# A change to a kernel

A Trainium2 kernel in raw Bass. Each change is traced through the code before it is run; then its result is given, and at the end why.

## The inputs

From the reference program:

~~~python
D_MODEL = 1024
BATCH = 1
SEQ = 512
DEPTH = 2
N_A_LAYERS = DEPTH // 2
N_B_LAYERS = DEPTH - N_A_LAYERS
CONV_WIDTH = 31
N_HEADS = 16
HEAD_DIM = D_MODEL // N_HEADS
D_FF = 4 * D_MODEL
D_PLE = 256
Q_BLOCK = 128
EPS = 1e-6
NEG_BIG = -1e30
DEPTH_2 = 1
LRU_WIDTH = 512
LRU_HEADS = 8
LRU_HEAD_DIM = LRU_WIDTH // LRU_HEADS
LRU_CONV = 4
LRU_C = 8.0
MOBA_HEADS = 8
MOBA_HEAD_DIM = 64
MOBA_WIDTH = MOBA_HEADS * MOBA_HEAD_DIM
MOBA_BLOCK = 256
MOBA_TOPK = 3
MOBA_Q_CHUNK = 16
MEM_LEN = 256
XATTN_HEADS = 4
XATTN_HEAD_DIM = 128
XATTN_WIDTH = XATTN_HEADS * XATTN_HEAD_DIM
N_BRANCH = 3
IN_COLS = 2 * LRU_WIDTH + 3 * MOBA_WIDTH + XATTN_WIDTH + N_BRANCH * D_MODEL
D_FF_2 = 3 * D_MODEL
FFN_CONV = 3
NORM_EPS = 1e-6
_drawn_inputs = setup_inputs
def setup_inputs(seed=0):
    out = dict(first_inputs(seed))
    for name, value in second_inputs(seed + 1).items():
        if name != "x":
            out[name + "_2"] = value
    return out
def setup_inputs(seed=0):
    import zlib
    import numpy as np
    out = dict(_drawn_inputs(seed))
    spreads = {}
    factors = {'mix_norm': 2.74,
     'conv_b_pw1': 5.219,
     'conv_b_dw': 2.767,
     'conv_ln_b': 5.596,
     'kv_norm': 4.45,
     'ple_norm': 8.0,
     'mix_norm_gain_2': 3.655,
     'lru_b_a_2': 29.157,
     'lru_b_x_2': 8.0,
     'mem_norm_gain_2': 8.0,
     'ffn_norm_gain_2': 10.471,
     'ffn_conv_b_2': 29.439,
     'final_norm_gain_2': 22.872,
     'lru_conv_b_2': 3.156}
    for name, (base, spread) in spreads.items():
        noise = np.random.default_rng([zlib.crc32(name.encode()), seed]).standard_normal(out[name].shape)
        drawn = base * np.exp(spread * noise) if base else spread * noise
        out[name] = __import__('jax').numpy.asarray(drawn.astype(out[name].dtype))
    for name, factor in factors.items():
        out[name] = (out[name] * factor).astype(out[name].dtype)
    return out
~~~

## The kernel

This version passes the check below. Parts that the changes do not touch are left out, as marked.

~~~python
from contextlib import ExitStack
import concourse.bass as bass
from concourse import mybir
F32 = mybir.dt.float32
F32R = mybir.dt.float32r
BF16 = mybir.dt.bfloat16
ALU = mybir.AluOpType
ACT = mybir.ActivationFunctionType
AX = mybir.AxisListType
P = 128
S = 512
D = 1024
# ... lines 13 to 72 left out
def build(nc, hbm, out):
# ... lines 74 to 135 left out
    with ExitStack() as ctx:
# ... lines 137 to 492 left out
        def _(pe):
# ... lines 494 to 528 left out
            def slabs_wide(at, x, group):
                bp = Pos(at["blk"] + 4 * group)
                for p in range(2):
# ... lines 532 to 534 left out
                    for t in range(QB):
                        b = bp.slot(4, t) if p else free_bank(bp, t)
                        for k in range(4 * p, 4 * p + 4):
                            X = slice(k % 4 * 256, k % 4 * 256 + 256)
# ... lines 539 to 663 left out
            for k in range(6):
                mean(k)
            slab_xs(Pos(memkv["slab"] + 4), Pos(memkv["blk"] + 4), M, 2)
            mean(6)
            mean(7).then_inc(mean_done, 1)
            def last_values(k0, k1, t=1):
                slab_xs(Pos(memkv["slab"] + 6), Pos(memkv["blk"] + 6), M, t + 1, first=t, k0=k0, k1=k1)
            last_values(0, 8, t=0)
            last_values(0, 2)
            for n, k in enumerate((0, 2, 4)):
                pe.wait_ge(cpair_done, n + 1)
                wide_columns(lsq[k], ms[:, 3], n == 0, False)
                last_values(n + 2, n + 3)
            pe.wait_ge(clast_done, 1)
            wide_columns(lsq[6], ms[:, 3], False, True).then_inc(cvar_done, 1)
            last_values(5, 8)
            spread(1, ln_diag, ms[:, 1])
            keep_busy(10, ms[:, 2], A)
            first_blocks(pw2, B, ln["split"], n=3)
            rest_of(pw2, B, 3, 8)
            def ffn_layer(l, X, H_):
                f = ffn[l]
                src = pw2 if l == 0 else wo
                gemm(f, X, ready=src["split"], hook=lambda: stat(src))
                with pe.Fori(0, 3) as i:
                    for s in range(16):
                        down = s < 8
                        slab_ws(Pos(f["slab"] + 8 + s, 16, i), Pos(f["blk"] + 8 + s, 16, i),
                                H_ if down else X, ready=Pos(f["split"], 8, i) if s == 0 else None)
                for s in range(8):
                    slab_ws(Pos(f["slab"] + 56 + s), Pos(f["blk"] + 56 + s), H_, ready=Pos(f["split"] + 24) if s == 0 else None)
                gemm(gate[l], X, ready=f["split"] + 32, hook=lambda: stat(f))
            ffn_layer(0, A, B)
            def kv_stats():
                stat(gate[0])
                col_stats()
            first_blocks(gq, B, gate[0]["split"], hook=kv_stats)
            rest_of(gq, B, 2, 8)
            pe.wait_ge(lo_done, kvsplit["split"] + 8)
            pe.wait_ge(wf_split, 1)
            for k in range(8):
                for part in (a_hi, a_lo):
                    m = pe.matmul(ms[0:64, 2, :], wf_parts[:, k], part[:, k], start=(k == 0 and part is a_hi), stop=(k == 7), skip_group_check=True)
            m.then_inc(f_stat, 1)
            gemm(gk, A)
            for group in range(2):
                slabs_wide(gv, A, group)
            def head_attention(at, n, queries, keys, values, before):
                t0, N = at["step"], 4 * n
                def S_(i):
                    j, qb = i // 4, ROW_TILE[i % 4]
                    w, bank = (qb + 1) * P, (ms, gp)[i % 2]
                    if i == 1:
                        for c in range(2):
                            wait_evac(pe, before, c)
                    if i >= 2:
                        pe.wait_ge(biased, t0 + 2 * i - 2)
                    for hh in range(2):
                        r = slice(64 * hh, 64 * hh + 64)
                        pe.matmul(bank[:, hh, 0:w], queries[r, j, qb * P:qb * P + P], keys[r, j, 0:w], start=True, stop=False)
                    for hh in range(2):
                        pe.matmul(bank[:, hh, qb * P:w], identb[:], tri[:], start=False, stop=True).then_inc(scored, 1)
                def T_(i):
                    for hh in range(2):
                        s = 2 * i + hh
                        pe.wait_ge(weighted, at["weighted"] + s + 1)
                        if i:
                            pe.wait_ge(pt_copied, at["pt"] + s - 1)
                        for kb in range(ROW_TILE[i % 4] + 1):
                            m = pe.transpose(ms[:, 2 + hh, kb * P:kb * P + P], prob_of[2 * ROW_TILE[i % 4] + hh][:, kb * P:kb * P + P], ident[:])
                        m.then_inc(transposed, 1)
                def V_(i):
                    j, qb = i // 4, ROW_TILE[i % 4]
                    pe.wait_ge(pt_copied, at["pt"] + 2 * i + 2)
                    if i % 4 == 0 and j >= 2:
                        pe.wait_ge(lo_done, at["split"] + j - 1)
                    for kb in range(qb + 1):
                        for hh in range(2):
                            c = j * P + 64 * hh
                            m = pe.matmul(gp[64 * hh:64 * hh + 64, 2 + j % 2, qb * P:qb * P + P], values[:, kb, c:c + 64],
# ... lines 744 to 756 stand in the diff
            def c_stats():
                pe.wait_ge(acc_done, gate[1]["acc"] + 7)
                columns(acc_sq, ms[:, 1])
                pe.wait_ge(fin_acc, 7)
                columns(acc_fin, ms[:, 1, QB:]).then_inc(col_stat, 1)
            first_blocks(gqx, A, fin["split"], n=3, hook=c_stats, hook_k=6)
            spread(2, fin_diag, ms[:, 0])
            rest_of(gqx, A, 3, 4)
            spread(3, var_diag, ms[:, 2])
            def memory_attention():
                at, N = xat, 16
                t0 = at["step"]
                def S_(i):
                    j, t = divmod(i, 4)
                    if t == 0:
                        wait_evac(pe, Pos(gqx["blk"]), j)
                    if i >= 2:
                        pe.wait_ge(exped, t0 + i - 1)
                    pe.matmul(ms[:, i % 2, 0:MEM], qx[:, j, t * P:t * P + P], mk[:, j, :], start=True, stop=True).then_inc(scored, 1)
                def T_(i):
                    pe.wait_ge(weighted, at["weighted"] + i + 1)
                    if i >= 2:
                        pe.wait_ge(pt_copied, at["pt"] + i - 1)
                    for kb in range(2):
                        m = pe.transpose(ms[:, 2 + i % 2, kb * P:kb * P + P], prob[:, i % 4, kb * P:kb * P + P], ident[:])
                    m.then_inc(transposed, 1)
                def V_(i):
                    j, t = divmod(i, 4)
                    if t == 0 and j < 2:
                        wait_evac(pe, Pos(gqx["blk"]), 2 + j)
                    if t == 0 and j >= 2:
                        pe.wait_ge(lo_done, at["split"] + j - 1)
                    pe.wait_ge(pt_copied, at["pt"] + i + 1)
                    for kb in range(2):
                        m = pe.matmul(gp[:, 2 + j % 2, t * P:t * P + P], mv[:, kb, j * P:j * P + P],
                                      probT[i % 4][:, kb * P:kb * P + P], start=(kb == 0), stop=(kb == 1), skip_group_check=True)
                    m.then_inc(pv_done, 1)
                for i in range(N + 4):
                    if i < N:
                        S_(i)
                    if i in (1, N):
                        slab_ws(Pos(gxg["slab"] + i // N), Pos(gxg["blk"] + i // N), A)
                    if 3 <= i < N + 3:
                        T_(i - 3)
                    if i >= 4:
                        V_(i - 4)
            memory_attention()
            def lru_gates(j):
                if j == 0:
                    pe.wait_ge(wg_ready, 64)
                pe.wait_ge(xa_c, 4 * (j + 1))
                if j:
                    pe.wait_ge(l_act, 5 * j - 3)
                    pe.wait_ge(l_moved, 2 * j)
                for hh in range(2):
                    r = slice(64 * hh, 64 * hh + 64)
                    pe.matmul(ms[:, hh, :], wg[r, j], xc[r, j], start=True, stop=True).then_inc(l_gate, 1)
            def branch(n, k0, ysplit, kn, late=4):
                at = br[n]
                for half in range(2):
                    sl, bl = at["slab"] + 6 * half, at["blk"] + 8 * half
                    for s in range(4):
                        if s == late and not half:
                            pe.wait_ge(lo_done, ysplit + kn)
                        slab_ws(Pos(sl + s), Pos(bl + s), A)
                        if n == 2 and s == 1:
                            lru_gates(2 * half)
                    pe.wait_ge(lo_done, ysplit + kn)
                    for s in range(2):
                        slab_ws(Pos(sl + 4 + s), Pos(bl + 4 + 2 * s), B, k0=k0, kk=4)
                        if n == 2 and s == 0:
                            lru_gates(2 * half + 1)
            for c in range(2):
                pe.wait_ge(lo_done, xat["split"] + 3 + c)
                rest_of(gxg, A, 2 + c, 3 + c)
            rest_of(gxg, A, 4, 8)
            branch(2, 4, xat["split"], 4)
            gemm(gqm, A, n_slabs=4)
            gemm(gkm, A, n_slabs=4)
            slabs_wide(gvm, A, 0)
# ... lines 837 to 890 left out
        def _(act):
# ... lines 892 to 1080 left out
            def up_hi(pos, fu, H_, k):
                next_w(pos)
                act.wait_ge(full, fu.at(k + 1))
                act.activation(H_[0][:, k], U[:, k % 2], ACT.Copy).then_inc(hi_done, 1)
            def last_norm_parts(c):
                if c == 0:
                    act.wait_ge(fin_gain_done, 1)
                if c >= 3:
                    act.wait_ge(fin_acc, c - 2)
                dst = acc_fin[:] if c == 0 else U[:, c % 2]
                act.activation(dst, h[:, c], ACT.Square, scale=col("final1", c)).then_inc(fin_sq, 1)
                act.activation(a_hi[:, c], h[:, c], ACT.Copy, scale=fin_gain[:, c:c + 1]).then_inc(hi_done, 1)
            def ffn_layer(l, X, H_):
                f = ffn[l]
                fu = f["full"]
                acc_high(pw2 if l == 0 else wo)
                for k in range(8):
                    if k == 0:
                        finish_norm(pw2 if l == 0 else wo)
                    up_hi(Pos(f["slab"] + k), Pos(fu), H_, k)
                with act.Fori(0, 3) as i:
                    for s in range(8):
                        next_w(Pos(f["slab"] + 8 + s, 16, i))
                    for k in range(8):
                        up_hi(Pos(f["slab"] + 16 + k, 16, i), Pos(fu + 8, 8, i), H_, k)
                for k in range(8):
                    next_of(f, 56 + k)
                    prep(k, X, "ple%d" % l, f, lambda: wait_evac(act, Pos(f["blk"] + 56), k))
                g = gate[l]
                acc_high(f)
                for c in range(9):
                    if c < 8:
                        next_of(g, c)
                        if c == 0:
                            finish_norm(f)
                        wait_evac(act, Pos(g["blk"]), c)
                        act.activation(ms[:, 2 + c % 2], T[:, c % 2], ACT.Sigmoid).then_inc(sg_done, 1)
                    if c >= 1:
                        act.wait_ge(hg_done, g["hg"] + c)
                        if l == 0:
                            prep(c - 1, B, "mix1", g, lambda: None)
                        else:
                            square(c - 1, g)
                            last_norm_parts(c - 1)
            ffn_layer(0, A, B)
            act.wait_ge(blk_done, gate[0]["blk"] + 8)
            acc_high(gate[0])
            for s in range(8):
                next_of(gq, s)
                if s == 0:
                    finish_norm(gate[0])
                    finish_col(0)
                for k in range(2 * s, min(2 * s + 2, 8)):
                    act.activation(a_hi[:, k], h[:, k], ACT.Copy, scale=col("kv", k)).then_inc(hi_done, 1)
                if s == 4:
                    act.wait_ge(wf_ready, 16)
                    act.wait_ge(wf_zero, 1)
                    act.activation(wf_parts[:, :, 0:16], wf[:], ACT.Copy).then_inc(wf_hi_done, 1)
            for s in range(8):
                next_of(gk, s)
                if s == 0:
                    act.wait_ge(f_v, 2)
                    act.activation(T[0:16, 2], T[0:16, 1], ACT.Exp, scale=-1.0).then_inc(f_exp, 1)
            for s in range(4):
                next_of(gv, 2 * s)
                next_of(gv, 2 * s + 1)
            def head_attention(at, X, k0, n):
                t0, N = at["step"], 4 * n
                def E_(s):
                    w = (ROW_TILE[s // 2 % 4] + 1) * P
                    act.wait_ge(biased, t0 + s + 1)
                    p = prob_of[2 * ROW_TILE[s // 2 % 4] + s % 2][:, 0:w]
                    act.activation(p, p, ACT.Exp, scale=-1.0, bias=nmax[:, s % 8:s % 8 + 1], accum_out=rsum[:, s % 8:s % 8 + 1]
                                   ).then_inc(exped, 1)
                def C_(s):
                    w = (ROW_TILE[s // 2 % 4] + 1) * P
                    act.wait_ge(transposed, t0 + s + 1)
                    if s >= 4:
                        act.wait_ge(pv_done, at["pv"] + s // 2 - 1)
                    act.activation(probT[s % 4][:, 0:w], ms[:, 2 + s % 2, 0:w], ACT.Copy).then_inc(pt_copied, 1)
# ... lines 1161 to 1174 stand in the diff
            act.wait_ge(sp_chain, 1)
            act.activation(sp[:, 1], sp[:, 0], ACT.Exp, scale=-1.0).then_inc(sp_e, 1)
            ffn_layer(1, B, A)
            next_of(gqx, 0)
            act.wait_ge(col_var, 2)
            root_of(2, colv2[:], 2.0 ** 20)
            diagonal(2, fin_diag)
            act.activation(rcol[:], colv2[:], ACT.Sqrt).then_inc(col_done, 1)
            root_of(3, colv[:], 2.0 ** 20)
            diagonal(3, var_diag)
            for s in range(1, 4):
                next_of(gqx, s)
            def memory_attention():
                at, N = xat, 16
                t0 = at["step"]
                def E_(i):
                    r = i % 4
                    act.wait_ge(biased, t0 + i + 1)
                    act.activation(prob[:, r, 0:MEM], ms[:, i % 2, 0:MEM], ACT.Exp, bias=nmax[:, r:r + 1],
                                   accum_out=rsum[:, r:r + 1]).then_inc(exped, 1)
                def C_(i):
                    act.wait_ge(transposed, t0 + i + 1)
                    if i >= 4:
                        act.wait_ge(pv_done, at["pv"] + i - 3)
                    act.activation(probT[i % 4][:, 0:MEM], ms[:, 2 + i % 2, 0:MEM], ACT.Copy).then_inc(pt_copied, 1)
                def H_(j):
                    act.wait_ge(pv_done, at["pv"] + 4 * (j + 1))
                    act.activation(b_hi[:, 4 + j], gp[:, 2 + j % 2], ACT.Copy).then_inc(hi_done, 1)
                for i in range(N + 3):
                    if i >= 3:
                        C_(i - 3)
                    if i < N:
                        E_(i)
                    if i >= 8 and i % 4 == 0:
                        H_(i // 4 - 2)
                    if i in (9, 13):
                        next_of(gxg, i // 4 - 2)
                H_(3)
            memory_attention()
            def branch(n):
                at = br[n]
                for half in range(2):
                    bp = Pos(at["blk"] + 8 * half)
                    for s in range(6):
                        next_of(at, 6 * half + s)
                        if s < 4:
                            wait_evac(act, bp, s)
                            act.activation(T[:, s], T[:, s], ACT.Sigmoid).then_inc(sg_done, 1)
            for s in range(2, 8):
                next_of(gxg, s)
            for j in range(4):
                wait_evac(act, Pos(gxg["blk"] + 4), j)
                act.activation(ga[:, j], ga[:, j], ACT.Gelu_apprx_tanh).then_inc(gelu_done, 1)
            def lru_hi(j):
                act.wait_ge(l_y, j + 1)
                act.activation(b_hi[:, j], ms[:, 3], ACT.Copy).then_inc(hi_done, 1)
            def lru_act(j):
                if j:
                    act.wait_ge(l_chain, 7 * j)
                for hh in range(2):
                    r = slice(64 * hh, 64 * hh + 64)
                    act.wait_ge(l_gate, 2 * j + hh + 1)
                    act.activation(km[r, 0], ms[r, hh], ACT.Sigmoid, bias=col("lru_ba", j)[r]).then_inc(l_act, 1)
                act.wait_ge(l_moved, 2 * j + 2)
                act.activation(km[:, 1], km[:, 1], ACT.Sigmoid, bias=col("lru_bx", j)).then_inc(l_act, 1)
                act.wait_ge(l_act, 5 * j + 2)
                if j == 0:
                    act.wait_ge(sp_chain, SP_OPS)
                act.activation(km[:, 3], km[:, 0], ACT.Tanh, scale=sp[:, 7, j:j + 1]).then_inc(l_act, 1)
                act.wait_ge(l_act, 5 * j + 4)
                if j:
                    act.wait_ge(lo_done, lru["split"] + j)
                act.activation(ms[:, 3], km[:, 3], ACT.Sqrt).then_inc(l_act, 1)
            def gate_sigmoid(half, s):
                wait_evac(act, Pos(br[2]["blk"] + 8 * half), s)
                act.activation(T[:, s], T[:, s], ACT.Sigmoid).then_inc(sg_done, 1)
            for half in range(2):
                for s in range(2):
                    next_of(br[2], 6 * half + s)
                    if half and s == 0:
# ... lines 1255 to 1307 left out
            def half_square(n, s):
                X = token_half[n]
# ... lines 1310 to 1331 left out
        def _(v):
# ... lines 1333 to 1492 left out
            def up_block(bp, c, spl, H_, k):
# ... lines 1494 to 1496 left out
                if k >= 1:
                    low_hid(spl, H_, k - 1)
            def low_hid(spl, H_, k):
                v.wait_ge(hi_done, spl.at(k + 1))
                tt(H_[1][:, k], U[:, k % 2], f32(H_[0][:, k]), ALU.subtract).then_inc(lo_done, 1)
# ... lines 1502 to 1505 left out
            def ffn_layer(l, X, H_):
# ... lines 1507 to 1510 left out
                for k in range(8):
                    up_block(Pos(f["blk"]), k, Pos(f["split"]), H_, k)
                low_hid(Pos(f["split"]), H_, 7)
                with v.Fori(0, 3) as i:
                    for k in range(8):
                        add_h(Pos(f["blk"] + 8, 16, i), k)
                    for k in range(8):
                        up_block(Pos(f["blk"] + 16, 16, i), k, Pos(f["split"] + 8, 8, i), H_, k)
                    low_hid(Pos(f["split"] + 8, 8, i), H_, 7)
# ... lines 1520 to 1555 left out
            v.wait_ge(rstd_done, gate[0]["norm"] + 1)
            for k in range(8):
                bp = Pos(gq["blk"])
                wait_blk(v, bp, k)
                b = bp.slot(4, k)
                stt(qT[:, k], gp[:, b], 0.125, rstd[:], ALU.mult, ALU.mult).then_inc(evac[b], 1)
                for n in range(2 * k - 2, min(2 * k, 8)):
                    if n >= 0:
                        low_h(kvsplit, n, A, "kv")
                if k == 5:
                    v.wait_ge(wf_hi_done, 1)
                    tt(wf_parts[:, :, 32:48], wf[:], f32(wf_parts[:, :, 0:16]), ALU.subtract).then_inc(wf_split, 1)
            def v_blocks(at, dst, n):
                for s in range(n):
                    for t in range(QB):
                        bp = Pos(at["blk"] + 4 * s)
                        wait_blk(v, bp, t)
                        b = bp.slot(4, t)
                        v.tensor_scalar(dst[:, t, HALF * s:HALF * s + HALF], gp[:, b], rcol[:, t:t + 1], None,
                                        ALU.mult).then_inc(evac[b], 1)
            R = slice(0, 16)
            f_, ax, e, z, z2, pl = T[R, 0], T[R, 1], T[R, 2], T[R, 3], U[R, 0], U[R, 1]
            chain = [0]
            def link(ins):
                chain[0] += 1
                ins.then_inc(f_chain, 1)
                v.wait_ge(f_chain, chain[0])
            def log1p_z(e, z, z2, rd, lk):
                lk(v.tensor_scalar(z2, e, 2.0, None, ALU.add))
                lk(v.reciprocal(rd, z2))
                lk(tt(z, e, rd, ALU.mult))
                lk(tt(z2, z, z, ALU.mult))
            def log1p_series(z, z2, pl, lk):
                lk(v.tensor_scalar(pl, z2, ATANH[-1], None, ALU.mult))
                for cf in ATANH[-2::-1]:
                    lk(stt(pl, pl, cf, z2, ALU.add, ALU.mult))
                lk(stt(pl, pl, 1.0, z, ALU.add, ALU.mult))
            for k in range(8):
                scaled(kT[:, k], Pos(gk["blk"]), k)
                if k == 0:
                    v.wait_ge(f_stat, 1)
                    link(tt(f_, ms[R, 2], rstd[R], ALU.mult))
                    link(tt(z2, ms[32:48, 2], rstd[32:48], ALU.mult))
                    link(tt(f_, f_, z2, ALU.add))
                    v.tensor_scalar(f_, f_, par[R, COL["b_f"]:COL["b_f"] + 1], None, ALU.add).then_inc(f_v, 1)
                    v.wait_ge(f_v, 1)
                    stt(ax, f_, -1.0, f_, ALU.mult, ALU.max).then_inc(f_v, 1)
                if k == 1:
                    v.wait_ge(f_exp, 1)
                    log1p_z(e, z, z2, ax, link)
                if k == 3:
                    log1p_series(z, z2, pl, link)
                if k == 5:
                    link(v.tensor_scalar(f_, f_, 0.0, None, ALU.min))
                    link(stt(pl, pl, 2.0, f_, ALU.mult, ALU.subtract))
                    link(v.memset(z2, 1.0))
                    v.tensor_tensor_scan(z, z2, pl, 0.0, ALU.mult, ALU.add).then_inc(f_v, 1)
            v.wait_ge(col_done, 1)
            v_blocks(gv, v_s, 2)
            def head_attention(at, X, k0, n, bias_of, ready):
                t0, N = at["step"], 4 * n
                def B_(s):
                    j, qb, hh = s // 8, ROW_TILE[s // 2 % 4], s % 2
                    w = (qb + 1) * P
                    if s % 8 < 2:
                        ready(2 * j + hh)
                    v.wait_ge(scored, t0 + s + 1)
                    if s >= 8:
                        v.wait_ge(transposed, t0 + s - 7)
                    v.sem_inc(step_open, 1)
                    v.tensor_tensor_reduce(prob_of[2 * qb + hh][:, 0:w], (ms, gp)[s // 2 % 2][:, hh, 0:w], bias_of(2 * j + hh, qb, w), -1.0, 3e38,
                                           ALU.add, ALU.min, nmax[:, s % 8:s % 8 + 1]).then_inc(biased, 1)
                def R_(i):
                    r, qb = 2 * i % 8, ROW_TILE[i % 4]
                    v.wait_ge(exped, t0 + 2 * i + 2)
                    v.reciprocal(rinv[:, r:r + 2], rsum[:, r:r + 2]).then_inc(sum_inv, 2)
                    v.wait_ge(sum_inv, t0 + 2 * i + 2)
                    for hh in range(2):
                        p = prob_of[2 * qb + hh][:, 0:(qb + 1) * P]
                        v.tensor_scalar(p, p, rinv[:, r + hh:r + hh + 1], None, ALU.mult).then_inc(weighted, 1)
# ... lines 1636 to 1649 stand in the diff
            for k in range(9):
                if k < 8:
                    add_h(Pos(wo["blk"]), k)
                if k >= 1:
                    prep(wo, k - 1, B, "ffn1")
            chain_sp = [0]
            def link_sp(ins):
                chain_sp[0] += 1
                ins.then_inc(sp_chain, 1)
                v.wait_ge(sp_chain, chain_sp[0])
            lam = par[:, COL["lam"]:COL["lam"] + 4]
            link_sp(stt(sp[:, 0], lam, -1.0, lam, ALU.mult, ALU.max))
            v.wait_ge(sp_e, 1)
            log1p_z(sp[:, 1], sp[:, 2], sp[:, 3], sp[:, 5], link_sp)
            log1p_series(sp[:, 2], sp[:, 3], sp[:, 4], link_sp)
            link_sp(v.tensor_scalar(sp[:, 6], lam, -1.0, 0.0, ALU.mult, ALU.max))
            link_sp(stt(sp[:, 6], sp[:, 4], 2.0, sp[:, 6], ALU.mult, ALU.add))
            link_sp(v.tensor_scalar(sp[:, 7], sp[:, 6], 4.0, None, ALU.mult))
            assert chain_sp[0] == SP_OPS
            ffn_layer(1, B, A)
            def link_fin(ins, n):
                ins.then_inc(fin_chain, 1)
                v.wait_ge(fin_chain, n)
            v.wait_ge(col_stat, 2)
            link_fin(v.tensor_scalar(colv[:], ms[:, 1, 0:QB], EPS, None, ALU.add), 1)
            link_fin(v.reciprocal(colv[:], colv[:]), 2)
            link_fin(tt(colv2[:], ms[:, 1, QB:2 * QB], colv[:], ALU.mult), 3)
            link_fin(v.tensor_scalar(colv2[:], colv2[:], EPS, None, ALU.add), 4)
            link_fin(v.reciprocal(colv2[:], colv2[:]), 5)
            tt(colv2[:], colv2[:], colv[:], ALU.mult).then_inc(col_var, 1)
            diagonal(2, fin_diag)
            diagonal(3, var_diag)
            v.wait_ge(row_done, 3)
            v.tensor_copy(rstd[:], ms[:, 0]).then_inc(fin_rows, 1)
            v.wait_ge(fin_rows, 1)
            for k in range(4):
                bp = Pos(gqx["blk"])
                wait_blk(v, bp, k)
                stt(qx[:, k], gp[:, bp.slot(4, k)], float(P) ** -0.5, rstd[:], ALU.mult, ALU.mult).then_inc(evac[bp.slot(4, k)], 1)
            v.wait_ge(row_done, 4)
            v.tensor_copy(var[:], ms[:, 2]).then_inc(fin_rows, 1)
            def memory_attention():
                at, N = xat, 16
                t0 = at["step"]
                def M_(i):
                    v.wait_ge(scored, t0 + i + 1)
                    v.tensor_reduce(nmax[:, i % 4:i % 4 + 1], ms[:, i % 2, 0:MEM], AX.X, ALU.max, negate=True).then_inc(biased, 1)
                def R_(i):
                    r = i % 4
                    v.wait_ge(exped, t0 + i + 1)
                    v.reciprocal(rinv[:, r:r + 1], rsum[:, r:r + 1]).then_inc(sum_inv, 1)
                    v.wait_ge(sum_inv, t0 + i + 1)
                    p = prob[:, r, 0:MEM]
                    v.tensor_scalar(p, p, rinv[:, r:r + 1], None, ALU.mult).then_inc(weighted, 1)
# ... lines 1704 to 1716 stand in the diff
                at = br[n]
                for half in range(2):
                    bp = Pos(at["blk"] + 8 * half)
                    if n != 2 and half:
                        v.wait_ge(gm_done, at["gm"] + 4)
                    for c in range(4):
                        scaled(T[:, c], bp, c)
                    for c in range(4):
                        v.wait_ge(sg_done, at["sg"] + 4 * half + c + 1)
                        wait_blk(v, bp, 4 + c)
                        b, m = bp.slot(4, 4 + c), merged[:, 4 * half + c]
                        if n == 2:
                            tt(m, gp[:, b], T[:, c], ALU.mult).then_inc(evac[b], 1)
                        else:
                            tt(T[:, c], gp[:, b], T[:, c], ALU.mult).then_inc(evac[b], 1)
                            wait_evac(v, bp, 4 + c)
                            tt(m, m, T[:, c], ALU.add).then_inc(gm_done, 1)
                        if n == 1 and half:
                            low(mrg["split"], c, a_lo[:, c], merged[:, c], a_hi[:, c])
            v.wait_ge(pad_zero, 2)
            for j in range(4):
                scaled(xap[:, j, 3:], Pos(gxg["blk"]), j)
            for j in range(4):
                scaled(ga[:, j], Pos(gxg["blk"] + 4), j)
                for t in range(4):
                    src = xap[:, j, t:t + S]
                    if t == 0:
                        wait_evac(v, Pos(gxg["blk"]), j)
                        m = v.tensor_scalar(xc[:, j], src, col("lru_w", j), col("lru_b", j), ALU.mult, ALU.add)
                    else:
                        v.wait_ge(xa_c, 4 * j + t)
                        m = stt(xc[:, j], src, col("lru_w", 4 * t + j), xc[:, j], ALU.mult, ALU.add)
                    m.then_inc(xa_c, 1)
            lch = [0]
            def link_l(ins):
                lch[0] += 1
                ins.then_inc(l_chain, 1)
                v.wait_ge(l_chain, lch[0])
            def lru_move(j):
                for hh in range(2):
                    v.wait_ge(l_gate, 2 * j + hh + 1)
                    v.tensor_copy(km[64 * hh:64 * hh + 64, 1], ms[64 - 64 * hh:128 - 64 * hh, hh]).then_inc(l_moved, 1)
            def lru_root(j):
                v.wait_ge(l_act, 5 * j + 4)
                if j:
                    v.wait_ge(lo_done, lru["split"] + j)
                link_l(v.tensor_scalar(U[:, 0], km[:, 3], 1.0, None, ALU.add))
                link_l(v.reciprocal(U[:, 0], U[:, 0]))
                link_l(v.tensor_scalar(km[:, 2], U[:, 0], 2.0, -1.0, ALU.mult, ALU.add))
            def lru_input(j):
                v.wait_ge(l_act, 5 * j + 5)
                link_l(tt(ms[:, 3], ms[:, 3], U[:, 0], ALU.mult))
                link_l(stt(ms[:, 3], ms[:, 3], 2.0, km[:, 1], ALU.mult, ALU.mult))
                link_l(tt(ms[:, 3], ms[:, 3], xc[:, j], ALU.mult))
            def lru_scan(j):
                link_l(v.tensor_tensor_scan(ms[:, 2], km[:, 2], ms[:, 3], 0.0, ALU.mult, ALU.add))
                v.wait_ge(gelu_done, j + 1)
                tt(ms[:, 3], ms[:, 2], ga[:, j], ALU.mult).then_inc(l_y, 1)
            def lru_low(j):
                low(lru["split"], j, b_lo[:, j], ms[:, 3], b_hi[:, j])
            def gate_in(half, c):
                scaled(T[:, c], Pos(br[2]["blk"] + 8 * half), c)
            def gate_out(half, c):
                bp = Pos(br[2]["blk"] + 8 * half)
                v.wait_ge(sg_done, br[2]["sg"] + 4 * half + c + 1)
                wait_blk(v, bp, 4 + c)
                b = bp.slot(4, 4 + c)
                tt(merged[:, 4 * half + c], gp[:, b], T[:, c], ALU.mult).then_inc(evac[b], 1)
            for half in range(2):
                gate_in(half, 0)
                gate_in(half, 1)
                lru_move(2 * half)
                lru_root(2 * half)
                gate_in(half, 2)
                lru_input(2 * half)
                gate_in(half, 3)
                lru_scan(2 * half)
                gate_out(half, 0)
                lru_low(2 * half)
                gate_out(half, 1)
# ... lines 1797 to 1866 left out
            def half_sum(n):
                X = token_half[n]
# ... lines 1869 to 1879 left out
            def half_out(n, bank, a, b):
                X = token_half[n]
# ... lines 1882 to 1987 left out
~~~

## The check

Each version is built for the chip and then run in the instruction-level simulator with its race detector on. The run must end, and the outputs must be finite and agree with the reference within bounds. A version can fail by a data race, a semaphore race, a deadlock, NaN or inf, wrong values, a read of memory that it has not written, or a refusal by the build. The simulator fills memory that was never written with NaN and refuses most reads of bytes that still belong to an earlier tile. The race detector takes semaphore waits and drains, with what follows from them, as order. Queue order serves between TensorE's matmuls and transposes, except in the row-tile case below; on another engine it does not order a compute instruction's write after an earlier compute instruction's read, whatever the distance. It also counts as data races, when nothing orders them, two engines on one PSUM bank and 32-partition quadrant, reads included; two matmuls from different row tiles of one tiling mode into one bank and quadrant; and two Pool instructions in which different Q7 cores both read or both write the same 16 partitions, the cores being counted from each operand's start partition. A wait on an engine's compute instruction covers its earlier compute instructions. Most reads of SBUF or PSUM bytes last written under another tensor's name are refused, padding included.

## Change 1, to the kernel above

~~~diff
--- before.py
+++ after.py
@@ -744,13 +744,17 @@
                                           probT[(2 * i + hh) % 4][:, kb * P:kb * P + P], start=(kb == 0), stop=(kb == qb),
                                           skip_group_check=True)
                     m.then_inc(pv_done, 1)
-                for i in range(N + 4):
+                for i in range(0, N + 4, 2):
                     if i < N:
                         S_(i)
-                    if 3 <= i < N + 3:
-                        T_(i - 3)
+                        S_(i + 1)
+                    if 2 <= i < N + 2:
+                        T_(i - 2)
                     if i >= 4:
                         V_(i - 4)
+                        V_(i - 3)
+                    if 2 <= i < N + 2:
+                        T_(i - 1)
             head_attention(fox, 8, qT, kT, v_s, Pos(gv["blk"] + 4))
             gemm(wo, A, ready=fox["split"])
             ffn_layer(1, B, A)
@@ -1161,14 +1165,14 @@
                 def H_(j):
                     act.wait_ge(pv_done, at["pv"] + 4 * (j + 1))
                     act.activation(X[0][:, k0 + j], gp[:, 2 + j % 2], ACT.Copy).then_inc(hi_done, 1)
-                for i in range(N + 3):
+                for i in range(N + 2):
                     for s in (2 * i, 2 * i + 1):
-                        if i >= 3:
-                            C_(s - 6)
+                        if i >= 2:
+                            C_(s - 4)
                         if i < N:
                             E_(s)
-                    if i >= 8 and i % 4 == 0:
-                        H_(i // 4 - 2)
+                    if i >= 7 and i % 4 == 3 and i < N + 1:
+                        H_((i - 7) // 4)
                 H_(n - 1)
             head_attention(fox, A, 0, 8)
             add_and_prep(wo, B, "ffn1")
@@ -1636,14 +1640,14 @@
                 def L_(j):
                     v.wait_ge(hi_done, at["split"] + j + 1)
                     tt(X[1][:, k0 + j], gp[:, 2 + j % 2], f32(X[0][:, k0 + j]), ALU.subtract).then_inc(lo_done, 1)
-                for i in range(N + 1):
+                for i in range(N + 2):
                     if i < N:
                         B_(2 * i)
                         B_(2 * i + 1)
-                    if i:
+                    if i >= 9 and i % 4 == 1:
+                        L_((i - 9) // 4)
+                    if 1 <= i <= N:
                         R_(i - 1)
-                    if i >= 8 and i % 4 == 0:
-                        L_(i // 4 - 2)
                 L_(n - 1)
             head_attention(fox, A, 0, 8, lambda r, qb, w: fbias[:, r % 4, 0:w],
                            lambda r: v.wait_ge(bias_ready[r % 4], 16 * (r // 4 + 1)))
@@ -1704,13 +1708,13 @@
                 def L_(j):
                     v.wait_ge(hi_done, at["split"] + j + 1)
                     tt(b_lo[:, 4 + j], gp[:, 2 + j % 2], f32(b_hi[:, 4 + j]), ALU.subtract).then_inc(lo_done, 1)
-                for i in range(N + 1):
+                for i in range(N + 2):
                     if i < N:
                         M_(i)
-                    if i:
+                    if i >= 9 and i % 4 == 1:
+                        L_((i - 9) // 4)
+                    if 1 <= i <= N:
                         R_(i - 1)
-                    if i >= 8 and i % 4 == 0:
-                        L_(i // 4 - 2)
                 L_(3)
             memory_attention()
             def branch(n, last=False):
~~~

### Trace

1. The diff, hunk by hunk.
 - PE `head_attention`: steps go in pairs, as S, S, T, V, V, T. It touches ms 0–1 and gp 0–1 (scores), ms 2–3 (transposes), gp 2–3 (outputs), and `scored`, `transposed`, `pv_done`.
 - ACT `head_attention`: the C lag drops from 3 units to 2 and H moves. It touches probT, X[0], `pt_copied`, `hi_done`.
 - DVE `head_attention`: L moves one unit later, ahead of R. It touches a_lo, `lo_done`, and the positions of `weighted` and `sum_inv`.
 - DVE `memory_attention`: L moves the same way. It touches b_lo and `lo_done`.

2. Coverage on PE for n=8, N=32. `range(0, N + 4, 2)` gives 0..34. S runs at 0..30 in pairs, so S0..S31. `2 <= i < N + 2` gives i=2..32, so T0,T2..T30 and T1..T31. V at i=4..34 gives V0..V31. Every step is issued once and in order within its kind, so `transposed` and `pv_done` still mean prefixes.

3. Coverage on ACT and DVE.
 - ACT: `range(N + 2)` reaches i=33, so C(0)..C(63). H sits at i=7,11,...,31, which is H0..H6; i=33 is not 3 mod 4, and `H_(n - 1)` adds H7.
 - DVE: L at 9,13,...,33 is L0..L6, then L7. R at i=1..32 is R0..R31.
 - If the function is also called with n=4 (such a call would be in left-out lines): PE gives V0..V15, H at 7,11,15 then H3, and L at 9,13,17 then L3. No step is lost.

4. Deadlock, first trips. PE order is S0 S1 | S2 S3 T0 T1 | S4 S5 T2 V0 V1 T3 | S6 S7 T4 V2 V3 T5. ACT order is E0, E1, C0/E2, C1/E3, C2/E4. DVE order is B0, B1 R0, B2 R1, B3 R2.
 - S2 needs B0 and S3 needs B1; both have S0 and S1.
 - T0 needs R0, hence E0.
 - T1's second head, s=3, waits `pt_copied` 2, so C(1). C(1) stands after E(4) on ACT, which needs B(4), hence S2, already issued. It also needs T0's second head.
 - S5 needs B3; B3 follows R1, which needs E1. Free.
 - T2 (s=4,5) needs C(2),C(3) in ACT unit 3; these need T1, and E(6) between them needs B3. Free.
 - C(4) waits `pv_done` at `s // 2 - 1` = 1, so V0. Is C2 wanted before V0 is issued? T3 wants C(4),C(5), and T3 comes after V0 and V1. The order that puts T3 last closes this.

5. Deadlock, a general even i.
 - S_{i+1} needs B_{i-1}, which needs T_{i-5} and, by DVE order, R_{i-3}, so E_{i-3}. ACT's C_{i-5} before that needs V_{i-7} and T_{i-5}. All precede on PE.
 - T_{i-2} needs R_{i-2}, so E_{i-2}, beside C_{i-4}, which needs V_{i-6} and T_{i-4}; it also needs C_{i-3}, which wants T_{i-3} and V_{i-5}. All come from the preceding PE trip.
 - V_{i-3} needs C_{i-3}, the same.
 - T_{i-1} needs C_{i-2}, which wants T_{i-2} and V_{i-4}, both earlier in this trip. It also needs R_{i-1}, behind B_i (S_i, T_{i-4}).
 - ACT blocks E_i behind C_{i-2}, but nothing before V_{i-4} on PE needs E_i. No cycle.

6. H and L in the loop. H_j, at unit 7+4j, waits V_{4j+3}, in PE trip 4j+6. The C_{4j+5} ahead of H_j on ACT needs T_{4j+5}, issued after that V, so H adds no new block. L_j sits in DVE unit 9+4j before R_{4j+8}; H_j needs no R beyond R_{4j+5} and no B beyond B_{4j+7}. V_{4j+8} waits `at["split"] + j - 1`, which is L_j; that V is in trip 4j+12, whose T_{4j+10} wants an R behind L_j. Consistent.

7. Last trips. PE trip 32 is T30 V28 V29 T31, and trip 34 is V30 V31. V28 waits `lo_done` split+6, L5, in DVE unit 29 after H5 at ACT unit 27. C30 needs T30 and V28; T31 needs C30; C31 needs T31 and V29; V31 needs C31. The chain ends, then H7 and L7 run.

8. Can a data race arise from earlier C or later V?
 - probT[s%4]: C(s) waits V_{s//2-2}, the reader of the same slot; it reads C(s-4)'s data. Ordered.
 - ms 2+hh: T(s) waits `at["pt"] + s - 1`, so C(s-2) has finished with that bank. ACT and PE never share it.
 - ms/gp 0–1: S_i waits `t0 + 2 * i - 2`, both B_{i-2}.
 - gp 2+j%2: H_j and L_j read one bank while V_{4j+4..4j+7} writes the other; L waits for H, and V_{4j+8} waits for L_j. V pairs start at even steps, so none straddles a change of j.

9. SBUF reuse.
 - prob_of has a period of eight s; B(s) waits `transposed` s-7, so T(s-8) is complete, behind `weighted` and E.
 - nmax[s%8] and rsum[s%8] ride the same chain.
 - rinv: R_i rewrites slots read by R_{i-4}; B(2i+1), earlier on DVE, waited for T(2i-7), which waited on that `weighted`. DVE queue order is not needed.
 - a_lo and a_hi get the same writers in the same order.

10. Neighbours after the loop. `gemm(wo, A, ready=fox["split"])` has left-out internals. What PE already knows there: T31 waited for R31, hence B31, so gp 0–1 are read; V31 waited for C31, so ms 2–3 are free, and H6 precedes C30 on ACT. DVE's tail is still R31, L6, L7, the old order. The guarantees are unchanged, and B's order on DVE is unaltered.

11. Memory attention. L0, L1, L2 are at i=9,13,17, then L3; R0..R15 at i=1..16. H0 is at ACT unit 8 after C5 and E8; it needs V3 (PE trip 7). M9 now stands ahead of L0: it needs S9, so E7 and PE trip 8, whose T5 needs R5. R8 follows L0, and H0 needs nothing past M8 and R5. V8 wants L0 in PE trip 12, V12 wants L1 in trip 16. L2 follows H2 at ACT unit 16, which needs C13, hence R13. No cycle. nmax[i%4] is safe: M_i follows S_i, which waits `t0 + i - 1`, covering E_{i-2} and so E_{i-4}.

12. Weighing. No certain or possible fault was found. No arithmetic or operand changes, so values and legality stay. The riskiest new ordering is C at lag 2 rewriting probT while V runs later; `act.wait_ge(pv_done, at["pv"] + s // 2 - 1)`, with V placed before the second T, closes both its race and its deadlock. The forecast is a pass, with small doubt over left-out waiters.

Verdict before the run: it passes the check (chance of passing: 90 in 100).

### Result

The version passed the check. It also gave the right result on a Trainium2 chip.

## Why change 1 passed

A near version deadlocked:

~~~text
DeadlockException: Deadlock detected!
simulate(): machine quiescent with 22 timeline(s) still parked — deadlock:
  core 0 I-10588: parked on SemWait { wait: SyncWait { sync_type: semaphore, id: 106, ant_name: Some("evacuated0"), wait_mode: sem_ge_imm, wait_value: Some(37), wait_reg: None }, receive_overhead_ns: 8 }
  core 0 I-13472: parked on SemWait { wait: SyncWait { sync_type: semaphore, id: 104, ant_name: Some("blk_done"), wait_mode: sem_ge_imm, wait_value: Some(145), wait_reg: None }, receive_overhead_ns: 7 }
[cut]
~~~

From that version to this one:

~~~diff
--- before.py
+++ after.py
@@ -1641,5 +1641,5 @@
                     v.wait_ge(hi_done, at["split"] + j + 1)
                     tt(X[1][:, k0 + j], gp[:, 2 + j % 2], f32(X[0][:, k0 + j]), ALU.subtract).then_inc(lo_done, 1)
-                for i in range(N + 1):
+                for i in range(N + 2):
                     if i < N:
                         B_(2 * i)
@@ -1647,5 +1647,5 @@
                     if i >= 9 and i % 4 == 1:
                         L_((i - 9) // 4)
-                    if i:
+                    if 1 <= i <= N:
                         R_(i - 1)
                 L_(n - 1)
@@ -1709,10 +1709,10 @@
                     v.wait_ge(hi_done, at["split"] + j + 1)
                     tt(b_lo[:, 4 + j], gp[:, 2 + j % 2], f32(b_hi[:, 4 + j]), ALU.subtract).then_inc(lo_done, 1)
-                for i in range(N + 1):
+                for i in range(N + 2):
                     if i < N:
                         M_(i)
                     if i >= 9 and i % 4 == 1:
                         L_((i - 9) // 4)
-                    if i:
+                    if 1 <= i <= N:
                         R_(i - 1)
                 L_(3)
~~~

The easiest place to break is the tail of DVE's loop after `L_` moved a unit later. With N = 32, `if i >= 9 and i % 4 == 1` fires at 9, 13, ..., 33, and only `for i in range(N + 2):` contains 33, where `L_(6)` is issued; `L_(n - 1)` then adds `L_(7)`. In `memory_attention` (N = 16) the same bound admits 17, so `L_(2)` runs before `L_(3)`. The guard `if 1 <= i <= N:` keeps the extra trip from issuing an R beyond the last.

The near version kept `range(N + 1)`. Its head attention issued `L_(0)` to `L_(5)` and `L_(7)`: seven of eight increments of `lo_done`, with the low part of block 6 never written. Its memory attention would have issued three of four.

`lo_done` is cumulative, so a later wait for the full count parks. Likely that is the wait of `gemm(wo, A, ready=fox["split"])`, whose body is left out. The message names waits on `evacuated0` (37) and `blk_done` (145), likely downstream, and is cut before any wait on `lo_done`.

The rule comes from the code: every increment that a wait counts must be issued.

The trace in hindsight. The forecast was right. Step 3 decided it: it ran the new bounds and counted "L0..L6, then L7", and step 11 did the same for memory attention; these are exactly the counts that the near version missed. Steps 4 to 7 traced the lag-2 waits and closed the deadlock risk with correct numbers. Step 12 ranked the rewrite of `probT` as the riskiest ordering; the near version's failure was instead in the count of `L_`. Step 10 rested partly on the left-out body of `gemm`, and step 3's n=4 call is unseen. The pass settles the doubt over left-out waiters for the simulator, and the chip run gave the right result.

To carry over. When a step of a software-pipelined loop moves one trip later, list the trips on which its condition fires and check that the loop bound still contains the last one, since a lost increment of a cumulative semaphore can stall a distant wait. Check also that any lengthened loop keeps its other steps guarded.
